# A change to a kernel

A Trainium2 kernel in raw Bass. Each change is traced through the code before it is run; then its result is given, and at the end why.

## The inputs

From the reference program:

~~~python
D_MODEL = 1024
BATCH = 1
SEQ = 2048
DEPTH = 1
D_LRU = D_MODEL // 2
D_CM = D_MODEL - D_LRU
D_MIX = D_LRU + D_CM
LRU_HEADS = 8
LRU_HEAD_DIM = D_LRU // LRU_HEADS
CM_GROUPS = 8
CONV_SHORT = 4
CONV_LONG = 31
LRU_C = 8.0
D_FF = ((8 * D_MODEL + 3 * 256 - 1) // (3 * 256)) * 256
D_IN = 2 * D_LRU + 2 * D_CM
EPS = 1e-6
kernel_name = "hymba_style_rglru_conformer_hybrid"
_drawn_inputs = setup_inputs
def setup_inputs(seed: int = 0) -> dict:
    key = jax.random.key(seed)
    ks = jax.random.split(key, 24)
    f32 = jnp.float32
    def nrm(k, shape, fan_in, scale=1.0):
        return jax.random.normal(k, shape, f32) * (scale * fan_in ** -0.5)
    def gain(k, shape):
        return 1.0 + 0.05 * jax.random.normal(k, shape, f32)
    def bias(k, shape):
        return 0.02 * jax.random.normal(k, shape, f32)
    u = jax.random.uniform(ks[9], (DEPTH, D_LRU), f32, 0.9, 0.999)
    a0 = u ** (1.0 / LRU_C)
    lru_lambda = jnp.log(a0) - jnp.log1p(-a0)
    return {
        "x": jax.random.normal(ks[0], (BATCH, SEQ, D_MODEL), f32),
        "norm_mix": gain(ks[1], (DEPTH, D_MODEL)),
        "w_in": nrm(ks[2], (DEPTH, D_MODEL, D_IN), D_MODEL),
        "conv4_w": nrm(ks[3], (DEPTH, CONV_SHORT, D_LRU), CONV_SHORT),
        "conv4_b": bias(ks[4], (DEPTH, D_LRU)),
        "gate_a_w": nrm(ks[5], (DEPTH, LRU_HEADS, LRU_HEAD_DIM, LRU_HEAD_DIM), LRU_HEAD_DIM),
        "gate_a_b": bias(ks[6], (DEPTH, D_LRU)),
        "gate_x_w": nrm(ks[7], (DEPTH, LRU_HEADS, LRU_HEAD_DIM, LRU_HEAD_DIM), LRU_HEAD_DIM),
        "gate_x_b": bias(ks[8], (DEPTH, D_LRU)),
        "lru_lambda": lru_lambda,
        "dw31_w": nrm(ks[10], (DEPTH, CONV_LONG, D_CM), CONV_LONG),
        "dw31_b": bias(ks[11], (DEPTH, D_CM)),
        "cm_ln_g": gain(ks[12], (DEPTH, D_CM)),
        "cm_ln_b": bias(ks[13], (DEPTH, D_CM)),
        "out_norm_lru": gain(ks[14], (DEPTH, D_LRU)),
        "out_norm_cm": gain(ks[15], (DEPTH, D_CM)),
        "w_out": nrm(ks[16], (DEPTH, D_MIX, D_MODEL), D_MIX, 0.5),
        "norm_ffn": gain(ks[17], (DEPTH, D_MODEL)),
        "w_gate": nrm(ks[18], (DEPTH, D_MODEL, D_FF), D_MODEL),
        "w_up": nrm(ks[19], (DEPTH, D_MODEL, D_FF), D_MODEL),
        "w_down": nrm(ks[20], (DEPTH, D_FF, D_MODEL), D_FF, 0.5),
        "norm_final": gain(ks[21], (D_MODEL,)),
    }
def setup_inputs(seed=0):
    import zlib
    import numpy as np
    out = dict(_drawn_inputs(seed))
    spreads = {}
    factors = {'gate_a_b': 8.0,
     'gate_x_b': 8.0,
     'dw31_b': 4.316,
     'cm_ln_g': 2.988,
     'cm_ln_b': 8.0,
     'out_norm_lru': 4.092,
     'out_norm_cm': 3.473,
     'norm_ffn': 3.088}
    for name, (base, spread) in spreads.items():
        noise = np.random.default_rng([zlib.crc32(name.encode()), seed]).standard_normal(out[name].shape)
        drawn = base * np.exp(spread * noise) if base else spread * noise
        out[name] = __import__('jax').numpy.asarray(drawn.astype(out[name].dtype))
    for name, factor in factors.items():
        out[name] = (out[name] * factor).astype(out[name].dtype)
    return out
~~~

## The kernel

This version passes the check below. Parts that the changes do not touch are left out, as marked.

~~~python
from contextlib import ExitStack
import concourse.bass as bass
from concourse import mybir
ALU = mybir.AluOpType
ACT = mybir.ActivationFunctionType
F32 = mybir.dt.float32
F32R = mybir.dt.float32r
BF16 = mybir.dt.bfloat16
P = 128
TILE = 512
KIB = 1024
EPS = 1e-6
LRU_C = 8.0
SCRATCH = 1024
def hybrid_block(nc, x, norm_mix, w_in, conv4_w, conv4_b, gate_a_w, gate_a_b, gate_x_w, gate_x_b,
                 lru_lambda, dw31_w, dw31_b, cm_ln_g, cm_ln_b, out_norm_lru, out_norm_cm,
                 w_out, norm_ffn, w_gate, w_up, w_down, norm_final, out):
    S, D = x.shape[1], x.shape[2]
    CH = conv4_b.shape[1]
    NJ = CH // P
    KD = D // P
    KH = KD // 2
    F = w_gate.shape[2]
    TAPS4, TAPS31 = conv4_w.shape[1], dw31_w.shape[1]
    HALF = 2 * TILE
# ... lines 26 to 28 left out
    TPH = HALF // P
    UNITS = NH * NJ
    PPAIRS = 2 * UNITS
    FI = F // P // 2
    WOQ = KD // 2
# ... lines 34 to 38 left out
    w_in_r = w_in.rearrange("a (k p) n -> p (a k) n", p=P)
# ... lines 40 to 46 left out
    R_BA, R_BX, R_LAM, R_LNG, R_LNB, R_ONL, R_ONC = range(R_C4B + 1, R_C4B + 8)
    NR = R_ONC + 1
# ... lines 49 to 54 left out
    with ExitStack() as ctx:
# ... lines 56 to 58 left out
        def sem(name):
            return ctx.enter_context(nc.semaphore(name))
        h_hi = at("h_hi", [P, KD, HALF], F32R, 0)
        h_lo = at("h_lo", [P, KD, HALF], F32R, 32 * KIB)
# ... lines 63 to 89 left out
        w_hi = [at(f"w_hi{s}", [P, 2, KD, P], F32R, (64 + 16 * s) * KIB) for s in range(2)]
        w_lo = [at(f"w_lo{s}", [P, 2, KD, P], F32R, (72 + 16 * s) * KIB) for s in range(2)]
# ... lines 92 to 98 left out
        w_raw = [at(f"w_raw{s}", [P, 2, KD, P], F32, o * KIB) for s, o in enumerate((128, 136, 200, 208))]
# ... lines 100 to 108 left out
        xt = [at(f"xt{s}", [P, D], F32, o * KIB) for s, o in enumerate((168, 172, 176, 160, 164, 200, 208, 212))]
# ... lines 110 to 127 left out
        ident = small("ident", P)
# ... lines 129 to 144 left out
        par_rows = hn[0]
# ... lines 146 to 153 left out
        SPP = len(CHUNKS)
# ... lines 155 to 173 left out
        ps = [ctx.enter_context(nc.psum_tensor(f"ps{b}", [P, TILE], F32)) for b in range(4)]
        acc = ctx.enter_context(nc.psum_tensor("acc", [P, HALF], F32))
        ps += [acc[:, 0:TILE], acc[:, TILE:HALF]]
        ps += [ctx.enter_context(nc.psum_tensor(f"ps{b}", [P, TILE], F32)) for b in (6, 7)]
        ps = [b[:, :] for b in ps]
        f32 = lambda ap: ap.bitcast(F32)
        s_par = sem("par_loaded")
# ... lines 181 to 183 left out
        s_part = sem("par_transposed")
# ... lines 185 to 192 left out
        s_hhi = sem("h_hi_ready")
        s_hlo = sem("h_lo_ready")
        s_aux_done = [sem(f"aux_done{b}") for b in range(2)]
        s_rr = sem("r_ready")
        s_w = [sem(f"w_loaded{s}") for s in range(2)]
        s_whi = sem("w_hi_ready")
        s_wlo = sem("w_lo_ready")
# ... lines 200 to 281 left out
        s_ost = sem("out_stored")
        MH = 2 * FI
# ... lines 284 to 301 stand in the diff
        TURN_FIRST = {(0, 1, 5): 0, (1, 0, 3): 1, (1, 0, 7): 2, (1, 1, 3): 3}
# ... lines 303 to 308 stand in the diff
        A_LO_DVE = {(0, 2): 1, (0, 3): 2, (0, 4): 3, (0, 5): 4}
        A_LO_DVE.update({(1, n): 5 + n for n in range(7)})
# ... lines 311 to 314 left out
        def xb(g):
            return g if g < 5 else g - 5 if g < TPH else (0, 1, 2, 5, 6, 7, 0, 1)[g - TPH]
        def x_loaded(g):
            b = xb(g)
            if b >= 3:
                return ((s_xr[2], 16), (s_xr[3], 16), (s_xr[0], 32), (s_xr[1], 16), (s_xr[0], 32))[b - 3]
            return s_x[b], 16 * sum(xb(o) == b for o in range(g + 1))
        def aux_x(g):
            return g if g < TPH else g + NS * (NJ - 1)
# ... lines 324 to 330 stand in the diff
            return w % 2 + 2 * (w // TPH) if w > 1 else 4 + w
        def from_sbuf(w):
            m = w // (TILE // P)
            first = w % (TILE // P)
            return m, nd[m][:, :, first * P:(first + 1) * P]
# ... lines 336 to 344 stand in the diff
        block = ctx.enter_context(nc.Block())
        @block.sync
        def _(sp_):
            def load_pair_from(q, a, b):
                sp_.dma_start(w_raw[q % 2][:, 0], a).then_inc(s_w[q % 2], 16)
                sp_.dma_start(w_raw[q % 2][:, 1], b).then_inc(s_w[q % 2], 16)
            def load_pair(q):
# ... lines 352 to 358 stand in the diff
                users = [o for o in range(g) if xb(o) == xb(g)]
                if users:
                    sp_.wait_ge(s_aux_done[1], aux_x(users[-1]) + 1)
                sp_.dma_start(xt[xb(g)][:, :], xr[g]).then_inc(x_loaded(g)[0], 16)
# ... lines 363 to 369 left out
                sp_.dma_start(y_scr[j, :, h * HALF:(h + 1) * HALF], gel[u % 2][:, :]).then_inc(s_yst[u % 2], 16)
            load_x(0)
# ... lines 372 to 380 stand in the diff
            for src, r, n in rows:
                sp_.dma_start(par_rows[r:r + n, 0:CH], src).then_inc(s_par, 16)
            for g in range(5, TPH):
                load_x(g)
            load_pair(1)
            sp_.wait_ge(s_init, 1)
            for g, w in enumerate((gate_a_w, gate_x_w)):
                for b in range(P // HD):
                    sp_.dma_start(gw_raw[b * HD:(b + 1) * HD, :, g, b * HD:(b + 1) * HD],
                                  w[0].rearrange("(j b) i o -> b i j o", b=P // HD)[b]).then_inc(s_gw, 16)
            def load_norm(m):
                cols = slice(m * TILE, (m + 1) * TILE)
                sp_.dma_start(nd[m][:, :, :], d_scr[:, :, cols].rearrange("j p s -> p j s")).then_inc(s_nld[m], 16)
                sp_.dma_start(ny[m][:, :, :], y_scr[:, :, cols].rearrange("j p s -> p j s")).then_inc(s_nld[m], 16)
            def store_swish(m):
                cols = slice(m * TILE, (m + 1) * TILE)
                sp_.wait_ge(s_ysw, NJ * (m + 1))
                sp_.dma_start(d_scr[:, :, cols].rearrange("j p s -> p j s"), nd[m][:, :, :]).then_inc(s_yswst[m], 16)
            def units_stored(n):
                for s in range(2):
                    sp_.wait_ge(s_dst[s], 16 * n // 2)
# ... lines 402 to 408 stand in the diff
            def load_raw(q):
                if q < PPAIRS:
                    load_pair(q)
                elif q < PPAIRS + WOQ:
                    load_w_out(q - PPAIRS)
            def load_y(w):
                if w >= 2:
                    sp_.wait_ge(s_ylo, w - 1)
                cols = slice(w * P, (w + 1) * P)
                if w in DIRECT:
                    for half in (slice(0, NJ // 2), slice(NJ // 2, NJ)):
                        sp_.dma_start(y_raw[yb(w)][:, half], y_scr[half, :, cols].rearrange("j p s -> p j s")
                                      ).then_inc(s_yl[w % 2], 16)
                    return
                sp_.dma_start(y_raw[yb(w)][:, 0:NJ], y_scr[:, :, cols].rearrange("j p s -> p j s")).then_inc(s_yl[w % 2], 16)
                sp_.dma_start(y_raw[yb(w)][:, NJ:KD], d_scr[:, :, cols].rearrange("j p s -> p j s")).then_inc(s_yl[w % 2], 16)
# ... lines 425 to 438 left out
            def load_matrix(m, i=None):
# ... lines 440 to 442 left out
                if i is None:
                    cols = [slice(m // 2 % FI * 2 * P + n * P, m // 2 % FI * 2 * P + (n + 1) * P) for n in range(2)]
                else:
                    cols = [bass.ds(i * (2 * P) + n * P, P) for n in range(2)]
                for n, (k, c) in enumerate(((hi, 0), (lo, 0), (hi, 1), (lo, 1))):
                    sp_.dma_start(m_raw[b][:, n], source[:, k, cols[c]]).then_inc(s_mraw[b], 16)
            load_raw(2)
            load_raw(3)
            for u in range(UNITS):
# ... lines 452 to 459 left out
                elif u == UNITS - 1:
# ... lines 461 to 463 left out
                    sp_.wait_ge(s_pair[3], PPAIRS - 1)
# ... lines 465 to 478 left out
                if u == NJ:
                    units_stored(NJ)
                    sp_.wait_ge(s_aux_done[1], aux_x(NT - 1) + 1)
                    load_norm(0)
            sp_.wait_ge(s_rm1, 1)
            load_w_out(3)
# ... lines 485 to 491 stand in the diff
            store_y(UNITS - 2)
# ... lines 493 to 500 left out
            for w in range(NT):
# ... lines 502 to 524 left out
                if w == LOAD_AT:
                    for n in range(2):
                        sp_.wait_ge(s_h2st[n], 16 * TPH // 2)
                    sp_.wait_ge(s_out[3], TPH)
# ... lines 529 to 646 left out
        def _(pool):
            g = nc.gpsimd
            g.memset(gw_raw[:, :, :, :], 0.0).then_inc(s_init, 1)
            g.memset(ident[:, :], 0.0).then_inc(s_init, 1)
            g.memset(mean_w[:, :], 1.0 / CH).then_inc(s_init, 1)
# ... lines 652 to 655 left out
            g.memset(glu[1][:, 0:PAD31], 0.0).then_inc(s_init, 1)
            pool.wait_ge(s_init, 8)
# ... lines 658 to 674 stand in the diff
                s = u % 2
                for st in range(NS):
# ... lines 677 to 712 left out
            def fold(m, what):
                into = ny[m] if what == "lru" else nsq[m]
                source = nd[m] if what == "mean" else into
                pool.wait_ge(*{"mean": (s_nld[m], 32), "lru": (s_sqy, m + 1), "var": (s_sq, m + 1),
                               "cm": (s_sq2, m + 1)}[what])
                g.tensor_tensor(into[:, 0:2], source[:, 0:2], source[:, 2:4], ALU.add).then_inc(s_fold, 1)
                pool.wait_ge(s_fold, folded(m, what) - 1)
                g.tensor_tensor(into[:, 0], into[:, 0], into[:, 1], ALU.add).then_inc(s_fold, 1)
            def y_lo_part(w):
# ... lines 722 to 726 left out
                else:
                    g.tensor_tensor(y_lo[yb(w)][:, :, :], y_raw[yb(w)][:, :, :], f32(y_hi[yb(w)][:, :, :]),
                                    ALU.subtract).then_inc(s_ylo, 1)
            gated(0)
            for u in range(UNITS):
                if u == N0:
                    fold(0, "mean")
                if u == N0 + 1:
                    fold(0, "lru")
                    fold(0, "var")
                if 2 * u + 2 < PPAIRS:
# ... lines 738 to 742 left out
                if u < UNITS - 1:
                    short_sums(u)
# ... lines 745 to 751 stand in the diff
                    pool.wait_ge(s_chi, u + 1)
                    g.tensor_tensor(c_lo[:, :], cv[u % 2][:, :], f32(c_hi[:, :]), ALU.subtract).then_inc(s_clo, 1)
                if 2 * u + 3 < PPAIRS:
# ... lines 755 to 783 left out
            fold(1, "cm")
            for w in range(3, NT):
# ... lines 786 to 792 left out
                    a_low(1)
                for m, first in NORM_STEP.items():
# ... lines 795 to 802 stand in the diff
                c, st, source, what = ((0, 0, y2s, "11"), (1, 0, u2s, "12"), (1, 1, p5s, "22"))[n]
# ... lines 804 to 807 left out
            def quad_sums(k, part):
                pool.wait_ge(s_qld, 64 * (k + 1))
                for n, (into, x1, op, x2_, waits) in enumerate(((3, 2, ALU.add, 3, 0), (2, 0, ALU.subtract, 2, 1),
                                                                (0, 3, ALU.subtract, 0, 2), (1, 1, ALU.subtract, 0, 3))):
# ... lines 812 to 877 left out
        def _(act):
            a = nc.scalar
            steps = [0]
            def step(ins):
                steps[0] += 1
# ... lines 883 to 889 stand in the diff
            def x_std(g):
                act.wait_ge(*x_loaded(g))
                step(a.activation(junk[:, :], xt[xb(g)][:, :], ACT.Square, accum_out=ssq[:, g:g + 1]))
                a.activation(rstd[:, g:g + 1], ssq[:, g:g + 1], ACT.Sqrt, bias=eps[:, 0:1], scale=1.0 / D).then_inc(s_std, 1)
            def x_hi(g):
                i = g % TPH
                for b in range(2):
                    act.wait_ge(s_aux_done[b], aux_x(g) + 1)
                    if g == TPH and b == 0:
                        act.wait_ge(s_pair[1], PPAIRS // NH)
# ... lines 900 to 906 stand in the diff
            def squares_cm(m):
                act.wait_ge(s_dc, m + 1)
                a.activation(nsq[m][:, :, :], nd[m][:, :, :], ACT.Square).then_inc(s_sq, 1)
            def norm_std(m, bank):
                act.wait_ge(s_var, m + 1)
                a.activation(nrs[m][:, :], ps[bank], ACT.Sqrt, bias=eps[:, 0:1]).then_inc(s_nstd, 1)
            def norm_rms_lru(m, bank):
                act.wait_ge(s_rm2, m + 1)
                a.activation(rms[:, 8 * m:8 * m + 8:2], ps[bank][:, 0:4], ACT.Sqrt, bias=eps[:, 0:1]).then_inc(s_rsty, 1)
            def norm_rms_cm(m, bank):
                act.wait_ge(s_rm1, m + 1)
                a.activation(rms[:, 8 * m + 1:8 * m + 8:2], ps[bank][:, 0:4], ACT.Sqrt, bias=eps[:, 0:1]).then_inc(s_rsts, 1)
# ... lines 919 to 929 left out
            def evacuate(u, st, first, between=()):
                s = u % 2
                cols = slice(st * TILE, (st + 1) * TILE)
                done = 2 * u + (1 if first else 2)
                act.wait_ge(s_pair[2 * st], done)
                if first:
# ... lines 936 to 938 left out
                    a.copy(glu[s][:, PAD31 + st * TILE:PAD31 + (st + 1) * TILE], ps[2 * st]).then_inc(s_free[2 * st], 1)
                else:
                    if st == 0 and u >= 1:
                        act.wait_ge(s_prod, (TAPS4 - 1) * u)
                    a.copy(xl[:, PAD4 + st * TILE:PAD4 + (st + 1) * TILE], ps[2 * st]).then_inc(s_free[2 * st], 1)
# ... lines 944 to 957 left out
                if first:
                    if u >= 1:
                        act.wait_ge(s_glu, (NS + 1) * (u - 1) + st + 1)
                    a.activation(sg[:, cols], ps[2 * st + 1], ACT.Sigmoid).then_inc(s_free[2 * st + 1], 1)
                else:
                    if st == 0 and u >= 2:
                        act.wait_ge(s_yst[s], 16 * (u // 2))
                    a.activation(gel[s][:, cols], ps[2 * st + 1], ACT.Gelu_apprx_tanh).then_inc(s_free[2 * st + 1], 1)
# ... lines 966 to 990 left out
            def gates(u, tiles=range(NS)):
                j = u % NJ
                for st in tiles:
                    cols = slice(st * TILE, (st + 1) * TILE)
# ... lines 995 to 997 left out
                    a.activation(decay_of(u)[:, cols], ps[6], ACT.Sigmoid, bias=col(j, R_BA)).then_inc(s_rr, 1)
# ... lines 999 to 1001 left out
                    a.activation(ib[:, cols], ps[7], ACT.Sigmoid, bias=col(j, R_BX)).then_inc(s_ir, 1)
# ... lines 1003 to 1020 left out
            def w_out_hi(n):
                act.wait_ge(*w_out_loaded(n))
                if n == 0:
                    act.wait_ge(s_pair[3], PPAIRS)
                for e in range(2):
                    ins = a.activation(wo_hi[:, 2 * n + e], w_raw[n][:, e].rearrange("p k c -> p (k c)"),
                                       ACT.Copy, scale=w_out_gain(2 * n + e))
                ins.then_inc(s_whi, 1)
            def c_split(u):
# ... lines 1030 to 1032 left out
                a.copy(c_hi[:, :], cv[u % 2][:, :]).then_inc(s_chi, 1)
            def y_split(w):
                act.wait_ge(s_yl[w % 2], 32 * (w // 2 + 1))
# ... lines 1036 to 1042 stand in the diff
                    act.wait_ge(s_out[3], w - 1)
                if w in DIRECT:
                    m, late = from_sbuf(w)
                    act.wait_ge(s_ysw, NJ * (m + 1))
                    a.copy(y_hi[yb(w)][:, 0:NJ], y_raw[yb(w)][:, 0:NJ])
                    a.copy(y_hi[yb(w)][:, NJ:KD], late).then_inc(s_yhi, 1)
                else:
# ... lines 1050 to 1061 stand in the diff
            act.wait_ge(s_parc, 2)
            a.activation(sp[1][:, :], sp[0][:, :], ACT.Exp).then_inc(s_rate, 1)
            split_hi(1)
            act.wait_ge(s_gw, 16 * 4)
            a.copy(gw_hi[:, :, :, :], gw_raw[:, :, :, :]).then_inc(s_gws, 1)
            for u in range(UNITS):
                evacuate(u, 0, True)
                evacuate(u, 1, True)
                if 2 * u + 2 < PPAIRS:
                    split_hi(2 * u + 2)
# ... lines 1072 to 1118 left out
            two_minus(UNITS - 1)
            y_split(2)
# ... lines 1121 to 1127 stand in the diff
                    act.wait_ge(s_tr[b], w + 1)
                    a.copy(h2t[w % 2][:, 4 * b:4 * b + 4], ps[6 + b].rearrange("p (k s) -> p k s", k=4)
# ... lines 1130 to 1135 left out
            def a_high(n):
                a.copy(a_hi[n][:, :, :], a_raw[n][:, :, :]).then_inc(s_ahi, 1)
            def raw_hi(m, b, count):
                act.wait_ge(s_mraw[b], 64 * count)
                a.copy(b_hi[b][:, :, :, :], m_raw[b][:, 0:3]).then_inc(s_mhi, 1)
            def sums_hi(m, b):
                act.wait_ge(s_t, 4 * m + 4)
                a.copy(t_hi[b][:, :, :, :], t_sum[b][:, :, :, :]).then_inc(s_mhi, 1)
# ... lines 1144 to 1198 left out
            def copy_y(m, i, b, first=False):
# ... lines 1200 to 1204 left out
                a.copy(y2s[:, :], BANK_Y).then_inc(s_copy, 1)
            def copy_p5(m, i, b, first=False):
# ... lines 1207 to 1211 left out
                a.copy(p5s[:, :], BANK_Z).then_inc(s_copy, 1)
            def copy_u2(m, i, b, first=False):
# ... lines 1214 to 1218 left out
                a.copy(u2s[:, :], BANK_X[b]).then_inc(s_copy, 1)
# ... lines 1220 to 1268 left out
            def chunks_hi(j, f_free=None, wd_free=None):
# ... lines 1270 to 1273 left out
                a.copy(f_hi[j % 3][:, 0:n], f_raw[j % 2][:, 0:n]).then_inc(s_dhi, 1)
# ... lines 1275 to 1278 left out
                a.copy(wd_hi[j % 3][:, 0:n], wd_raw[j % 2][:, 0, 0:n]).then_inc(s_dhi, 1)
# ... lines 1280 to 1317 left out
        def _(dve):
            v = nc.vector
            steps = [0]
            def step(ins):
                steps[0] += 1
                ins.then_inc(s_dve, 1)
                dve.wait_ge(s_dve, steps[0])
            def x_norm(g):
# ... lines 1326 to 1329 left out
                v.scalar_tensor_tensor(out=xt[xb(g)][:, :], in0=xt[xb(g)][:, :], scalar=rstd[:, g:g + 1],
                                       in1=g_row[:, :], op0=ALU.mult, op1=ALU.mult).then_inc(s_xn, 1)
            def x_lo(g):
                i = g % TPH
# ... lines 1334 to 1340 stand in the diff
                v.tensor_copy(par[:, :], ps[3][:, 0:NJ * NR]).then_inc(s_parc, 1)
            def decay_input():
                dve.wait_ge(s_parc, 1)
                lam = par[:, R_LAM:NJ * NR:NR]
                step(v.tensor_scalar(sp[1][:, :], lam, -1.0, None, ALU.mult))
                v.tensor_tensor(sp[0][:, :], lam, sp[1][:, :], ALU.min).then_inc(s_parc, 1)
            def decay_rate():
                lam = par[:, R_LAM:NJ * NR:NR]
# ... lines 1349 to 1369 left out
            def pair_weights():
                taps = par[:, :].rearrange("p (j r) -> p j r", r=NR)
# ... lines 1372 to 1378 left out
            x_lo(0)
            x_lo(1)
# ... lines 1381 to 1388 stand in the diff
            pair_weights()
            gate_weights_lo()
            def norm_centre(m, bank):
                dve.wait_ge(s_mean, m + 1)
                v.tensor_tensor(nd[m][:, :, :], nd[m][:, :, :], ps[bank][:, None, :].broadcast_to([P, NJ, TILE]),
                                ALU.subtract).then_inc(s_dc, 1)
# ... lines 1395 to 1408 left out
            def scan(u):
                h, j = divmod(u, NJ)
                s = u % 2
                dve.wait_ge(s_sic, u + 1)
                dve.wait_ge(s_a, u + 1)
                if u == NJ:
                    dve.wait_ge(s_hl, NJ)
                v.tensor_tensor_scan(cv[s][:, :], decay_of(u)[:, :], su[:, :], 0.0 if h == 0 else hl[:, j:j + 1],
                                     ALU.mult, ALU.add).then_inc(s_h, 1)
                if h == 0:
# ... lines 1419 to 1425 stand in the diff
                                                 scalar=w_out_gain(k), in1=f32(wo_hi[:, k]),
                                                 op0=ALU.mult, op1=ALU.subtract)
                ins.then_inc(s_wlo, 1)
            def add_row(w, between=None):
                if w == 4:
                    norm_rms(1)
                if w % 4 == 0:
                    dve.wait_ge(s_rms, w // 4 + 1)
                dve.wait_ge(s_xr[w % 4], 16 * (w // 4 + 1 + (2, 1, 1, 1)[w % 4]))
                line = row[w % 4]
                for group in range(2):
                    if group and between:
                        between()
                    for dh in range(2):
                        e = 2 * group + dh
                        cols = slice(dh * TILE, (dh + 1) * TILE)
                        dve.wait_ge(s_out[e], w + 1)
                        if group:
                            dve.wait_ge(s_outf[dh], w + 1)
                        v.scalar_tensor_tensor(out=line[:, cols], in0=ps[e],
                                               scalar=rms[:, 2 * w + group:2 * w + group + 1],
                                               in1=line[:, cols], op0=ALU.mult, op1=ALU.add).then_inc(s_outf[e], 1)
            def short_taps(u):
                c = cv[u % 2]
                dve.wait_ge(s_tap0, u + 1)
                for k in range(1, TAPS4):
                    ins = v.scalar_tensor_tensor(out=c[:, :], in0=xl[:, k:k + HALF], scalar=col(u % NJ, R_C4 + k),
# ... lines 1453 to 1455 left out
                ins.then_inc(s_conv4, 1)
            def c_low(u):
                dve.wait_ge(s_chi, u + 1)
                v.tensor_tensor(c_lo[:, :], cv[u % 2][:, :], f32(c_hi[:, :]), ALU.subtract).then_inc(s_clo, 1)
            def beside(u, place):
# ... lines 1461 to 1477 left out
                if place == SCALE_AT:
                    norm_times(0)
                if place == SHORT_AT:
                    short_taps(u)
                for n in range(WOQ):
                    if place == W_OUT_AT[n]:
                        w_out_lo(n)
                        if n == 0:
# ... lines 1486 to 1496 stand in the diff
                h, j = divmod(u, NJ)
                t, d = glu[u % 2], dst[u % 2]
                even, odd = ps[4], ps[5]
                bias = col(j, R_DWB)
                done = {}
                def counted(name, ins):
                    steps[0] += 1
                    done[name] = steps[0]
                    ins.then_inc(s_dve, 1)
# ... lines 1506 to 1575 left out
            def weight_sum(m, b, n, loaded=None):
# ... lines 1577 to 1584 left out
                v.tensor_tensor(into, in0, in1, ALU.subtract).then_inc(s_t, 1)
# ... lines 1586 to 1589 left out
            def row_scaled(w):
                dve.wait_ge(s_std2, w + 1)
                step(v.reciprocal(rstd[:, w:w + 1], rstd[:, w:w + 1]))
# ... lines 1593 to 1599 stand in the diff
                                       in1=g_row[:, :], op0=ALU.mult, op1=ALU.mult).then_inc(s_hn, 1)
            def norm_between(w):
# ... lines 1602 to 1606 left out
            for w in range(NT):
                if w == 0:
                    add_row(2)
# ... lines 1610 to 1633 left out
            def sum12(m, i, b, first=False):
# ... lines 1635 to 1638 left out
                v.tensor_tensor(u2s[:, :] if b else gt[:, 1, 0:TILE], u2s[:, :], ps[0], ALU.add).then_inc(s_c, 1)
# ... lines 1640 to 1653 left out
            def f_sum6(i, first=False):
# ... lines 1655 to 1658 left out
                v.tensor_tensor(fs[:, 3], gt[:, 0, TILE:HALF], gt[:, 0, 0:TILE], ALU.subtract).then_inc(s_fsd, 1)
# ... lines 1660 to 1733 left out
            DOWN = (2, 3, 6, 7, 4, 5, 0, 1)
# ... lines 1735 to 1741 left out
            def down_sums(p, e):
# ... lines 1743 to 1746 left out
                for n, (r, dh, op) in enumerate(TO[m]):
                    tile = x2[row_tile(e, r)][:, dh * TILE:(dh + 1) * TILE]
                    ins = v.tensor_tensor(tile, tile, ps[DOWN[e]], op)
                ins.then_inc(s_downf, 1)
# ... lines 1751 to 1782 left out
        def _(pe):
            def product(bank, lhs, rhs, chunks, start=True, stop=True, before=None, more=False):
                for n, c in enumerate(chunks):
# ... lines 1786 to 1790 left out
                    mm = pe.matmul(bank, lhs[1](c), rhs[0](c), start=False, stop=last, skip_group_check=more)
                return mm
            def pair(whi, wlo, hhi, hlo, used, tile_ready=None, turn=None):
                for st in range(NS):
                    cols = slice(st * TILE, (st + 1) * TILE)
                    if tile_ready:
                        tile_ready(st)
                    for e in range(2):
                        if used is not None:
                            pe.wait_ge(s_free[2 * st + e], used)
                        product(ps[2 * st + e],
                                (lambda k: whi[:, e, k], lambda k: wlo[:, e, k]),
                                (lambda k: hhi[:, k, cols], lambda k: hlo[:, k, cols]),
                                range(KD), before=turn and (lambda k: turn(st, e, k))).then_inc(s_pair[2 * st + e], 1)
# ... lines 1805 to 1814 stand in the diff
                gates = sum(aux_g(u, st) < use for u in range(UNITS) for st in range(NS))
                if turned:
                    pe.wait_ge(s_hlo, 2 * (turned - 1) + b + 1)
                if gates:
                    pe.wait_ge(s_rr if b == 0 else s_ir, gates)
            def summed(m, what):
                if (m, what) in FOLDS:
                    pe.wait_ge(s_fold, folded(m, what))
                    return (ny if what == "lru" else nsq)[m], 1
                tile, ready = {"mean": (nd[m], s_nld[m]), "lru": (ny[m], s_sqy),
                               "var": (nsq[m], s_sq), "cm": (nsq[m], s_sq2)}[what]
                pe.wait_ge(ready, 32 if what == "mean" else m + 1)
                return tile, NJ
            def norm_rows(m, what, bank, done):
                tile, chunks = summed(m, what)
                for j in range(chunks):
                    mm = pe.matmul(ps[bank], mean_w[:, :], tile[:, j], start=j == 0, stop=j == chunks - 1)
                mm.then_inc(done, 1)
            def norm_columns(m, what, bank, done):
                tile, chunks = summed(m, what)
                for t in range(TILE // P):
                    for j in range(chunks):
                        mm = pe.matmul(ps[bank][:, t:t + 1], tile[:, j, t * P:(t + 1) * P], mean_w[:, 0:1],
                                       start=j == 0, stop=j == chunks - 1)
                mm.then_inc(done, 1)
            def norm_mean(m, bank):
                norm_rows(m, "mean", bank, s_mean)
            def norm_var(m, bank):
                norm_rows(m, "var", bank, s_var)
            def norm_sums_lru(m, bank):
                norm_columns(m, "lru", bank, s_rm2)
            def norm_sums_cm(m, bank):
                norm_columns(m, "cm", bank, s_rm1)
# ... lines 1848 to 1860 stand in the diff
                        pe.wait_ge(s_parc, 1)
                def turn(st, e, k):
                    if q % 2 == 1 and q > 1 and (st, e, k) == GATES_REST:
                        gates_tile(q // 2 - 1, 1)
                    if q in (2 * N0 + 2, 2 * N0 + 4) and (st, e, k) == NORM_BETWEEN:
                        pe.wait_ge(s_rr, NS * (q // 2 - 1))
                        pe.wait_ge(s_ir, NS * (q // 2 - 1))
                        if q == 2 * N0 + 2:
                            norm_mean(0, 6)
# ... lines 1870 to 1875 stand in the diff
                    if r == 2 * NJ - 1 and h + 1 < NH and (st, e, k) in TURN_FIRST:
                        turn_x((h + 1) * TPH + TURN_FIRST[st, e, k])
                pair(w_hi[q % 2], w_lo[q % 2], h_hi, h_lo, q if q else None, tiles if r == 0 else None, turn)
# ... lines 1879 to 1889 left out
            def gates_tile(u, st):
                j = u % NJ
                cols = slice(st * TILE, (st + 1) * TILE)
# ... lines 1893 to 1905 left out
            pe.wait_ge(s_free[3], PPAIRS)
# ... lines 1907 to 1909 left out
            def turn_h2(w):
                pe.wait_ge(s_hn, w + 1)
                for b in range(2):
# ... lines 1913 to 1916 left out
                    for k in range(4):
                        c = (4 * b + k) * P
                        mm = pe.transpose(ps[6 + b][:, k * P:(k + 1) * P], hn[w % 2][:, c:c + P], ident[:, :])
                    mm.then_inc(s_tr[b], 1)
            for b in range(4):
                pe.wait_ge(s_free[b], PPAIRS)
# ... lines 1923 to 1940 left out
            for w in range(NT):
                b = yb(w)
                pe.wait_ge(s_ylo, w + 1)
                for group in range(2):
# ... lines 1945 to 1951 stand in the diff
                            norm_steps(w)
                        cols = slice(dh * TILE, (dh + 1) * TILE)
                        if w:
                            pe.wait_ge(s_outf[e], w)
                        elif e == 3:
                            gates_tile(UNITS - 1, 1)
                            pe.wait_ge(s_dc, 2)
                        product(ps[e],
                                (lambda k: y_hi[b][:, k], lambda k: y_lo[b][:, k]),
                                (lambda k: wo_hi[:, k, cols], lambda k: wo_lo[:, k, cols]),
                                range(group * NJ, (group + 1) * NJ)).then_inc(s_out[e], 1)
# ... lines 1963 to 2023 left out
            DOWN = (2, 3, 6, 7, 4, 5, 0, 1)
# ... lines 2025 to 2030 left out
            def down_step(j):
                p, k = STEPS[j]
                pe.wait_ge(s_dlo, 2 * j + 2)
                for e in range(NB):
# ... lines 2035 to 2038 left out
                    mm = down_product(j, e, k == 0, k == SPP - 1)
                    if k == SPP - 1:
                        mm.then_inc(s_down, 1)
                if k < SPP - 1:
                    mm.then_inc(s_down, 1)
# ... lines 2044 to 2048 left out
            for e in range(NB):
                mm = down_product(last - 1, e, False, False)
# ... lines 2051 to 2071 left out
~~~

## The check

Each version is built for the chip and then run in the instruction-level simulator with its race detector on. The run must end, and the outputs must be finite and agree with the reference within bounds. A version can fail by a data race, a semaphore race, a deadlock, NaN or inf, wrong values, a read of memory that it has not written, or a refusal by the build. The simulator fills memory that was never written with NaN and refuses most reads of bytes that still belong to an earlier tile.

## Change 1, to the kernel above

~~~diff
--- before.py
+++ after.py
@@ -284,18 +284,18 @@
         MATS = NH * MH
         QUADS = (1, 3, 5, 7)
         N0 = NJ + 1
+        FIRST_APART = 1
         EVENS = TAPS31 // 2 + 1
         SUMS_AT, SPLIT_AT = 8, EVENS
         CONV_END = EVENS + 1 + EVENS // 2
         SCAN_AT, CENTRE_AT = CONV_END, 16
         W_OUT_AT = (12, 12, 13, 13)
         INVERSE_AT, SCALE_AT = CONV_END, 3
-        CENTRE_AT_LAST, ROW_AT = 13, (15, CONV_END)
+        CENTRE_AT_LAST, ROW_AT = 13, (14, CONV_END)
         X_EARLY = {NJ - 3: range(TPH, TPH + 3), NJ - 2: range(TPH + 3, NT - 2)}
         X_NORM_AT = {NT - 2: 13, NT - 1: 14}
         X_LO_AT = (10, 11, 12, 14, 15, 16, 17, 19)
         SHORT_AT = 12
-        SCAN_AT_LAST = 14
         NORM_STEP = {2: 3, 3: 5}
         DIRECT = (0, TPH // 2, TPH // 2 + 1)
         TURNED = {3: (0, 1), 4: (2, 3)}
@@ -303,6 +303,7 @@
         TURN_REST_FIRST = {(0, 0, 0): 4, (0, 0, 3): 5, (0, 0, 6): 6, (0, 1, 1): 7}
         TURN_REST = {(0, 0, 0): 4, (0, 0, 4): 5, (0, 1, 0): 6, (0, 1, 4): 7}
         GATES_REST = (0, 0, 5)
+        PARAMETERS_AT = (0, 1, 4)
         NORM_BETWEEN = (0, 1, 2)
         LOAD_AT, SUM_AT = 9, (11, 12)
         A_LO_POOL = {(0, 0): 1, (0, 1): 2, (0, 6): 3}
@@ -324,7 +325,7 @@
         def aux_g(u, st):
             return (TPH if u < NJ - 1 else NT) + NS * u + st
         FOLDS = [(0, "mean"), (0, "lru"), (0, "var"), (1, "var"), (1, "cm")]
-        FOLDS += [(2, "mean"), (2, "var"), (2, "lru"), (3, "mean"), (2, "cm"), (3, "var"), (3, "lru"), (3, "cm")]
+        FOLDS += [(2, "mean"), (2, "lru"), (2, "var"), (3, "mean"), (2, "cm"), (3, "lru"), (3, "var"), (3, "cm")]
         def folded(m, what):
             return 2 * (FOLDS.index((m, what)) + 1)
         def yb(w):
@@ -336,9 +337,13 @@
         def decay_of(u):
             return uw[u // (UNITS - 1)]
         AUX_USES = NT + NS * UNITS
+        def w_loaded(q):
+            return s_w[q % 2], 32 * (q // 2 + 1) + (16 if q % 2 else -16)
+        def turn_bank(g, b):
+            return ps[4 + b] if g < TPH and g % 2 else ps[6 + b]
         def w_out_loaded(n):
             q = PPAIRS + n
-            return ((s_w[q % 2], 32 * (q // 2 + 1)), (s_w[q % 2], 32 * (q // 2 + 1)),
+            return (w_loaded(q), w_loaded(q),
                     (s_gw, 16 * 4 + 32), (s_par, 16 * 11 + 32))[n]
         def w_out_gain(k):
             return col(k % NJ, R_ONL if k < NJ else R_ONC)
@@ -352,7 +357,7 @@
                 u, which = divmod(q, 2)
                 j = u % NJ
                 if q >= 2:
-                    sp_.wait_ge(s_wlo, q - 1)
+                    sp_.wait_ge(s_wlo, FIRST_APART + q - 1)
                 c0 = 2 * CH * (1 - which) + j * P
                 load_pair_from(q, w_in_r[:, :, c0:c0 + P], w_in_r[:, :, c0 + CH:c0 + CH + P])
             def load_x(g):
@@ -372,9 +377,10 @@
             sp_.dma_start(g_row[:, :], norm_mix.broadcast_to([P, D])).then_inc(s_gmix, 16)
             load_x(1)
             load_x(2)
-            load_pair(0)
+            sp_.dma_start(w_raw[0][:, 0], w_in_r[:, :, 2 * CH:2 * CH + P]).then_inc(s_w[0], 16)
             load_x(3)
             load_x(4)
+            sp_.dma_start(w_raw[0][:, 1], w_in_r[:, :, 3 * CH:3 * CH + P]).then_inc(s_w[1], 16)
             rows = [(dw31_w[0], R_DW, TAPS31), (dw31_b, R_DWB, 1), (conv4_w[0], R_C4, TAPS4), (conv4_b, R_C4B, 1),
                     (gate_a_b, R_BA, 1), (gate_x_b, R_BX, 1), (lru_lambda, R_LAM, 1), (cm_ln_g, R_LNG, 1),
                     (cm_ln_b, R_LNB, 1), (out_norm_lru, R_ONL, 1), (out_norm_cm, R_ONC, 1)]
@@ -402,7 +408,7 @@
                     sp_.wait_ge(s_yst[s], 16 * n // 2)
             def load_w_out(n):
                 if n < 2:
-                    sp_.wait_ge(s_wlo, PPAIRS + n - 1)
+                    sp_.wait_ge(s_wlo, FIRST_APART + PPAIRS + n - 1)
                 for e in range(2):
                     sp_.dma_start(w_raw[n][:, e].rearrange("p k c -> p (k c)"),
                                   w_out_r[:, 2 * n + e]).then_inc(w_out_loaded(n)[0], 16)
@@ -485,7 +491,7 @@
             load_y(2)
             for w in range(3):
                 load_residual(w)
-            sp_.wait_ge(s_wlo, PPAIRS + 3)
+            sp_.wait_ge(s_wlo, FIRST_APART + PPAIRS + 3)
             sp_.dma_start(g_row[:, :], norm_ffn.broadcast_to([P, D])).then_inc(s_gmix, 16)
             sp_.wait_ge(s_aux_done[1], AUX_USES)
             load_y(3)
@@ -658,17 +664,15 @@
             g.affine_select(out=ident[:, :], in_=ident[:, :], compare_op=ALU.not_equal, fill=1.0, base=0,
                             pattern=[[-1, P]], channel_multiplier=1).then_inc(s_init, 1)
             def split_lo(q):
-                pool.wait_ge(s_whi, q + 1)
+                pool.wait_ge(s_whi, FIRST_APART + q + 1)
                 g.tensor_tensor(w_lo[q % 2][:, :, :, :], w_raw[q % 2][:, :, :, :], f32(w_hi[q % 2][:, :, :, :]),
                                 ALU.subtract).then_inc(s_wlo, 1)
             def output(u):
                 pool.wait_ge(s_h, u + 1)
                 g.tensor_tensor(gel[u % 2][:, :], gel[u % 2][:, :], cv[u % 2][:, :], ALU.mult).then_inc(s_fin, 1)
-            pool.wait_ge(s_whi, 1)
             for e in range(2):
-                for c in (slice(0, KH), slice(KH, KD)):
-                    ins = g.tensor_tensor(w_lo[0][:, e, c], w_raw[0][:, e, c], f32(w_hi[0][:, e, c]), ALU.subtract)
-            ins.then_inc(s_wlo, 1)
+                pool.wait_ge(s_whi, e + 1)
+                g.tensor_tensor(w_lo[0][:, e], w_raw[0][:, e], f32(w_hi[0][:, e]), ALU.subtract).then_inc(s_wlo, 1)
             split_lo(1)
             def gated(u):
                 h, j = divmod(u, NJ)
@@ -745,7 +749,7 @@
                 if u == UNITS - 1:
                     pool.wait_ge(s_conv4, UNITS)
                     y_lo_part(0)
-                    pool.wait_ge(s_wlo, PPAIRS + WOQ)
+                    pool.wait_ge(s_wlo, FIRST_APART + PPAIRS + WOQ)
                 if u >= 1:
                     scan_input(u - 1)
                 if u < UNITS - 1:
@@ -795,8 +799,8 @@
                     if w == {2: 3, 3: 6}[m]:
                         fold(m, "mean")
                     if w - first == 2:
+                        fold(m, "lru")
                         fold(m, "var")
-                        fold(m, "lru")
                     if w - first == 4:
                         fold(m, "cm")
             def hidden(m, i, n):
@@ -883,7 +887,7 @@
                 ins.then_inc(s_act, 1)
                 act.wait_ge(s_act, steps[0])
             def split_hi(q):
-                act.wait_ge(s_w[q % 2], 32 * (q // 2 + 1))
+                act.wait_ge(*w_loaded(q))
                 if q >= 2:
                     act.wait_ge(s_pair[3], q - 1)
                 a.copy(w_hi[q % 2][:, :, :, :], w_raw[q % 2][:, :, :, :]).then_inc(s_whi, 1)
@@ -900,7 +904,7 @@
                     if g == TPH + TPH // 2 and b == 0:
                         act.wait_ge(s_pair[3], PPAIRS // NH)
                     a.copy(h_hi[:, 4 * b:4 * b + 4, i * P:(i + 1) * P],
-                           ps[6 + b].rearrange("p (k s) -> p k s", k=4)).then_inc(s_hhi, 1)
+                           turn_bank(g, b).rearrange("p (k s) -> p k s", k=4)).then_inc(s_hhi, 1)
             def squares_lru(m):
                 act.wait_ge(s_nld[m], 32)
                 a.activation(ny[m][:, :, :], ny[m][:, :, :], ACT.Square).then_inc(s_sqy, 1)
@@ -1036,7 +1040,7 @@
                 if w == 0:
                     act.wait_ge(s_conv31, UNITS - 1)
                 elif w == 1:
-                    act.wait_ge(s_wlo, PPAIRS + 1)
+                    act.wait_ge(s_wlo, FIRST_APART + PPAIRS + 1)
                 elif w == 2:
                     act.wait_ge(s_fin, UNITS - 1)
                 elif w >= 4:
@@ -1050,12 +1054,20 @@
                     a.copy(y_hi[yb(w)][:, :, :], y_raw[yb(w)][:, :, :]).then_inc(s_yhi, 1)
             act.wait_ge(s_init, 9)
             step(a.activation(rstd[:, 0:1], eps[:, 0:1], ACT.Sqrt))
+            def first_weights_hi(e):
+                act.wait_ge(s_w[e], 16)
+                a.copy(w_hi[0][:, e], w_raw[0][:, e]).then_inc(s_whi, 1)
             for g in range(3):
                 x_std(g)
             x_hi(0)
-            split_hi(0)
+            first_weights_hi(0)
             x_hi(1)
-            for g in range(3, TPH):
+            x_std(3)
+            x_hi(2)
+            x_std(4)
+            x_hi(3)
+            first_weights_hi(1)
+            for g in range(5, TPH):
                 x_std(g)
                 x_hi(g - 1)
             x_hi(TPH - 1)
@@ -1121,7 +1133,7 @@
             y_split(3)
             def h2_copy(w):
                 if w == 0:
-                    act.wait_ge(s_wlo, PPAIRS + WOQ)
+                    act.wait_ge(s_wlo, FIRST_APART + PPAIRS + WOQ)
                 elif w >= 2:
                     act.wait_ge(s_h2st[w % 2], 16 * (w // 2))
                 for b in range(2):
@@ -1334,7 +1346,7 @@
                 for b in range(2):
                     dve.wait_ge(s_hhi, 2 * g + b + 1)
                     cols = slice(i * P, (i + 1) * P)
-                    v.tensor_tensor(h_lo[:, 4 * b:4 * b + 4, cols], ps[6 + b].rearrange("p (k s) -> p k s", k=4),
+                    v.tensor_tensor(h_lo[:, 4 * b:4 * b + 4, cols], turn_bank(g, b).rearrange("p (k s) -> p k s", k=4),
                                     f32(h_hi[:, 4 * b:4 * b + 4, cols]), ALU.subtract).then_inc(s_hlo, 1)
             def parameters():
                 dve.wait_ge(s_part, 1)
@@ -1381,8 +1393,7 @@
             for g in range(3, TPH):
                 x_norm(g)
                 x_lo(g - 1)
-                if g == 6:
-                    parameters()
+            parameters()
             x_lo(TPH - 1)
             decay_input()
             decay_rate()
@@ -1419,7 +1430,7 @@
                     dve.wait_ge(s_h, u + 1)
                     v.tensor_copy(hl[:, j:j + 1], cv[s][:, HALF - 1:HALF]).then_inc(s_hl, 1)
             def w_out_lo(n):
-                dve.wait_ge(s_whi, PPAIRS + n + 1)
+                dve.wait_ge(s_whi, FIRST_APART + PPAIRS + n + 1)
                 for e in range(2):
                     k = 2 * n + e
                     ins = v.scalar_tensor_tensor(out=wo_lo[:, k], in0=w_raw[n][:, e].rearrange("p k c -> p (k c)"),
@@ -1486,11 +1497,9 @@
                             c_low(u)
                 if place == CENTRE_AT_LAST:
                     norm_centre(1, 3)
-                if place == SCAN_AT_LAST:
-                    scan(u - 1)
                 if place == ROW_AT[0]:
                     norm_rms(0)
-                    add_row(0)
+                    add_row(0, lambda: scan(u - 1))
                 if place == ROW_AT[1]:
                     add_row(1)
             def conv31(u):
@@ -1593,7 +1602,7 @@
                 if w == 0:
                     dve.wait_ge(s_gmix, 32)
                     dve.wait_ge(s_rm1, 1)
-                    dve.wait_ge(s_wlo, PPAIRS + WOQ)
+                    dve.wait_ge(s_wlo, FIRST_APART + PPAIRS + WOQ)
                 if w >= 2:
                     dve.wait_ge(s_tr[1], w - 1)
                 v.scalar_tensor_tensor(out=hn[w % 2][:, :], in0=row[w % 4][:, :], scalar=rstd[:, w:w + 1],
@@ -1805,10 +1814,13 @@
             def turn_x(g):
                 pe.wait_ge(s_xn, g + 1)
                 for b in range(2):
-                    free_aux(b, aux_x(g))
+                    if g >= TPH:
+                        free_aux(b, aux_x(g))
+                    elif g >= 2:
+                        pe.wait_ge(s_hlo, 2 * (g - 2) + b + 1)
                     for k in range(4):
                         c = (4 * b + k) * P
-                        mm = pe.transpose(ps[6 + b][:, k * P:(k + 1) * P], xt[xb(g)][:, c:c + P], ident[:, :])
+                        mm = pe.transpose(turn_bank(g, b)[:, k * P:(k + 1) * P], xt[xb(g)][:, c:c + P], ident[:, :])
                     mm.then_inc(s_aux_done[b], 1)
             def free_aux(b, use):
                 turned = sum(aux_x(g) < use for g in range(NT))
@@ -1848,13 +1860,14 @@
             pe.wait_ge(s_init, 9)
             for g in range(TPH // 2):
                 turn_x(g)
-            pe.wait_ge(s_par, 16 * 11)
-            for j in range(NJ):
-                mm = pe.transpose(ps[3][:, j * NR:(j + 1) * NR], par_rows[0:NR, j * P:(j + 1) * P], ident[0:NR, 0:NR])
-            mm.then_inc(s_part, 1)
+            def turn_parameters():
+                pe.wait_ge(s_par, 16 * 11)
+                for j in range(NJ):
+                    mm = pe.transpose(ps[3][:, j * NR:(j + 1) * NR], par_rows[0:NR, j * P:(j + 1) * P], ident[0:NR, 0:NR])
+                mm.then_inc(s_part, 1)
             def project(q):
                 h, r = divmod(q, 2 * NJ)
-                pe.wait_ge(s_wlo, q + 1)
+                pe.wait_ge(s_wlo, q + 1 if q == 0 else FIRST_APART + q + 1)
                 def tiles(st):
                     pe.wait_ge(s_hlo, 2 * (h * TPH + (st + 1) * TILE // P))
                     if q == 0 and st == 1:
@@ -1870,6 +1883,10 @@
                         else:
                             norm_var(0, 7)
                             norm_sums_lru(0, 6)
+                    if q == 0 and (st, e, k) == (0, 1, 0):
+                        pe.wait_ge(s_wlo, FIRST_APART + 1)
+                    if q == 0 and (st, e, k) == PARAMETERS_AT:
+                        turn_parameters()
                     turns = (TURN_REST if h else TURN_REST_FIRST) if r == 0 else {}
                     if (st, e, k) in turns:
                         turn_x(h * TPH + turns[st, e, k])
@@ -1945,7 +1962,7 @@
                     if group:
                         norm_sums(w)
                     if w == 0:
-                        pe.wait_ge(s_wlo, PPAIRS + WOQ // 2 * (group + 1))
+                        pe.wait_ge(s_wlo, FIRST_APART + PPAIRS + WOQ // 2 * (group + 1))
                     for dh in range(2):
                         e = 2 * group + dh
                         if e == 3:
~~~

### Trace

1. Hunks in order, effect only.
- Constants: `FIRST_APART = 1`, `ROW_AT[0]` 15 to 14, `SCAN_AT_LAST` removed, `PARAMETERS_AT = (0, 1, 4)` added.
- `FOLDS`: for m=2 and m=3, "lru" now precedes "var".
- Helpers: `w_loaded(q)` gives semaphore and count for `s_w`; `turn_bank` sends odd g below TPH to ps[4]/ps[5]; `w_out_loaded` uses `w_loaded`.
- SP: `s_wlo` waits shift by one. The first pair splits: `w_raw[0][:, 0]` on `s_w[0]`, `w_raw[0][:, 1]` on `s_w[1]`.
- Pool: `split_lo` waits `s_whi` one higher; the first split is two instructions, each incrementing `s_wlo`; the lru fold moves before var.
- ACT: `split_hi` uses `w_loaded`; `x_hi` reads `turn_bank`; `first_weights_hi(e)` replaces `split_hi(0)`; prologue reordered.
- DVE: `x_lo` reads `turn_bank`; `parameters()` follows the loop; in the last unit `scan(u - 1)` runs inside `add_row(0)`.
- PE: `turn_x` waits change; parameter transposes move into `project(0)`; `s_wlo` thresholds shift.

2. Fold order. Does the Pool produce folds in the order of `FOLDS`? `NORM_STEP = {2: 3, 3: 5}`. At w=3 comes mean(2); w=5 gives lru(2), var(2); w=6 gives mean(3); w=7 gives cm(2), because m=2 comes first in the dict, then lru(3), var(3); w=9 gives cm(3). The list reads mean2, lru2, var2, mean3, cm2, lru3, var3, cm3. They match, so `folded` counts the right increments. The PE's `norm_steps` order is left out.

3. Counts on `s_w`. For q=0, `w_loaded` gives `s_w[0]`, 32-16=16: one half. For q=1, `s_w[1]`, 32+16=48: the stray half (16) plus pair 1 (32). For q=2, `s_w[0]`, 64-16=48: 16+32. For q=3, `s_w[1]`, 80: 16+32+32. For the last odd q=15, 32*8+16=272: 16 plus eight pairs at 32. The totals agree. W_out n=0,1 continue as q=PPAIRS, PPAIRS+1, also consistent.

4. Counts on `s_whi`/`s_wlo`. ACT gives 1 and 2 for the halves, 3 for q=1, so `split_lo(1)` waits `FIRST_APART + 2` = 3, right. Pool gives `s_wlo` 1, 2, then 3. `load_pair(2)` waits `1 + 2 - 1` = 2: both halves of w_raw[0] are split. `project(0)` waits 1, then 2 at `(0, 1, 0)` before e=1 reads `w_lo[0][:, 1]`; `project(1)` waits 3. `w_out_lo(n)` waits PPAIRS+n+2. All consistent. The e=1 high half is covered because Pool's second increment follows `s_whi` at 2.

5. Transpose banks. Can `turn_x(g)` overwrite a bank still being read? For g=2, banks 6/7 were filled by g=0; the wait is `s_hlo >= 2*0+b+1`, the completion of `x_lo(0)` on that b. That DVE read itself follows `s_hhi`, so ACT has also finished. g=3 on ps[4]/ps[5] waits for `x_lo(1)`; g=7 waits for `x_lo(5)`. g=0 and g=1 are first writes. The first gate use is aux number 8: turned=8, wait `s_hlo >= 14+b+1`, which covers g=6 on ps[6]/ps[7] too. The conv use of ps[4]/ps[5] on DVE comes after its own `x_lo(7)`, which follows ACT's read. This closes.

6. Moved parameters. Is there a cycle? In `project(0)`, PE issues turns 4, 5, 6, then 7 at `(0,1,1)`, then the parameters at `(0,1,4)`. Turn 7 needs `s_xn` 8 and `s_hlo` 12; DVE has x_norm(7) and x_lo(5) before `parameters()`. x_lo(6) needs x_hi(6), whose turn is at `(0,0,6)`. DVE's `s_part` wait then follows PE's increment. PE waits for `s_parc` only at st=1, before ps[3] accumulates. The parameter transpose writes ps[3] while the open group is in ps[1], a different bank. No cycle here. ACT's `s_parc` 2 comes after x_hi(7), whose turn is already issued.

7. ACT prologue: can it stall PE's four early turns? x_hi(0), first half, x_hi(1), x_std(3), x_hi(2), x_std(4), x_hi(3), second half. turn_x(3) needs x_norm(3), which needs x_std(3), and x_lo(1), which needs x_hi(1). `first_weights_hi(1)` needs only a load. PE waits for `s_wlo` 2 after turn 6 at `(0,0,6)`; turn 5 needs x_std(5), placed after the second half, and turn 6 needs x_std(6). Each is reached without `s_wlo` 2. No deadlock.

8. Late scan. `add_row(0, lambda: scan(u - 1))` calls it before group 1. Group 0 waits for `s_out[0]`, `s_out[1]`, whose PE work needs `s_ylo` 1 and `s_wlo` PPAIRS+3. Pool's `y_lo_part(0)` waits for `s_conv4` at place 12, and w_out_lo runs at 12 and 13. The scan's `s_sic` comes from Pool after `s_wlo` PPAIRS+WOQ+1, also satisfied by place 13. Nothing printed makes group 0 depend on the scan; parts of the PE order are left out.

9. Now the sharing of `s_w[1]`. Question: can the wait `act.wait_ge(s_w[e], 16)` with e=1 be met by anything other than the `w_raw[0][:, 1]` load? The other increments are `load_pair(1)`: two DMAs into `w_raw[1]`, each 16 on `s_w[1]`. SP issues them after the parameter rows and load_x(5), (6), (7). xb(5..7) = 0, 1, 2, so those wait for `s_aux_done[1]` at 1, 2, 3: turns 0, 1, 2 finished.

Do those turns imply that `w_raw[0][:, 1]` landed? Turn 2 needs `s_xn` 3 and `s_hlo` 1 and 2, from x_norm(2), x_hi(0) and x_lo(0). ACT issues x_hi(0) before either weight wait. None of it waits for `s_w[1]`. Nor is the issue of `load_pair(1)` held by ACT's wait: ACT reaches it after x_hi(3), which needs turn 3, while SP needs only turn 2.

10. Consequence. Up to three DMAs share `s_w[1]` in flight, and ACT waits for 16 out of 48. The Trainium skill's page on DMA states that completion is not FIFO per issuing engine, that each engine's share increments separately, and that with two in-flight DMAs on one semaphore a wait can pass before the earlier one has landed. So part of pair 1's increments can stand in for missing ones of `w_raw[0][:, 1]`, and `a.copy(w_hi[0][:, e], w_raw[0][:, e])` could read unlanded bytes. Being on the same SP queue does not order them.

11. Does the unchanged sharing behave alike? `x_loaded` gives buffers 5 and 7 the full total of 32 on shared `s_xr[0]`, and reloads on `s_x[b]` wait for the earlier buffer's turn. Before the change, `s_w[1]` carried only pair 1 at 32, and pair 3 was held by `s_wlo`. The partial wait with unordered increments is new. `s_w[0]` is safe: pair 2 waits for `s_wlo` 2, which follows ACT's wait for 16.

12. Weighing. Folds, counts, banks, parameter move and scan close on printed lines. The wait `s_w[1] >= 16` stands open: different unordered increments can satisfy it on every build, even if the usual timing lands the half first. The forecast is a report of a semaphore race on `s_w[1]`, met in the prologue; any stale read of `w_raw[0][:, 1]` would be its consequence.

Verdict before the run: it fails with a semaphore race (chance of passing: 10 in 100).

### Result

The version failed with a semaphore race.

~~~text
SemaphoreRace: Activation (I-2231) waits for semaphore $121 w_loaded1 >= 16, which can be met by SP (I-237) (incremented it to 16) and also by SP (I-256) (incremented it to 48): on hardware the wait may pass after either.
~~~

## Trying a fix

Step 10 found this: I-2231 is `first_weights_hi(1)` waiting for `w_loaded1` at 16, I-237 the load of `w_raw[0][:, 1]`, I-256 the DMA of `load_pair(1)` that raises the total to 48. The repair must order pair 1 after that wait; `s_whi` at 2 already proves it passed.

~~~diff
--- before.py
+++ after.py
@@ -389,4 +389,5 @@
             for g in range(5, TPH):
                 load_x(g)
+            sp_.wait_ge(s_whi, 2)
             load_pair(1)
             sp_.wait_ge(s_init, 1)
~~~

Both pair 1 increments now follow ACT's wait for 16, so only the first-half load can meet it; the total of 48 stays right. The new risk is a deadlock, but `s_whi` 2 needs x tiles 0 to 3, turns 0 to 3 and the half load, all issued before this point or without it. A fault hidden behind the race, in the late scan or left-out PE order, weighs more. Chance of passing: 87 in 100.

The patched version passed the check.

The patched version passes the check; it was not run on a chip. The patch cures the fault and keeps the split load. It gives up overlap: pair 1 and the gate loads behind it now wait for ACT's second copy. "must order pair 1" is too strong, since a semaphore of its own for the second half would also do. "first-half load" names the wrong half: the load that meets the wait is that of `w_raw[0][:, 1]`, the second half of pair 0. "x tiles 0 to 3" and "the half load" are short: `x_std(4)` precedes `x_hi(3)`, so tile 4 is needed too, and `first_weights_hi(0)` comes earlier on ACT, so the load of `w_raw[0][:, 0]` is needed as well. Both loads are issued before the new wait.

## Why change 1 failed

The deciding rule is in the Trainium skill's DMA page: increments of two DMAs in flight on one semaphore can fill a count before the earlier one has landed. A chip could therefore copy bytes of `w_raw[0][:, 1]` that have not landed yet into `w_hi[0][:, 1]` (not run).

Before the change, pair 0 was loaded wholly on `s_w[0]`, and `s_w[1]` carried pair 1 alone until ACT's wait for its full count. Pair 3 was held back by `s_wlo`.

The trace in hindsight. The forecast was right. Step 9 decided it: the waits before `load_pair(1)` reach turns 0 to 2, which do not depend on the half load. Step 10 then drew the consequence that the message reports. Both hold.

The wait that step 12 left open is the one that the message names. Step 8 rested partly on left-out PE lines, as it says, and step 2 left the order of `norm_steps` open for the same reason. The failing run settles neither. The patched version passes with both hunks in place, so no second fault showed behind the race, though no run tested either hunk alone. Step 12's "usual timing" was a guess; in the failing run the half load's increment to 16 did come first.

To carry over. When a load is split and one part moves to another load's semaphore, check that the next DMA on that semaphore is issued only after each wait for a partial count has passed, or after the increments which that wait counts have arrived; issue order on the same SP queue provides neither.
